# A change to a kernel

A Trainium2 kernel in raw Bass. Each change is traced through the code before it is run; then its result is given, and at the end why.

## The inputs

From the reference program:

~~~python
D_MODEL = 1024
BATCH = 1
SEQ = 256
DEPTH = 1
DEC_BATCH = 1
DEC_SEQ = 1024
PAST_LEN = 128
GLA_HEADS = 4
GLA_DK = D_MODEL // 8
GLA_DV = D_MODEL // 4
GLA_QK_W = GLA_HEADS * GLA_DK
GLA_V_W = GLA_HEADS * GLA_DV
GLA_RANK = 16
GLA_TAU = 16.0
GLA_CHUNK = 64
DILATED_GROUPS = ((128, 1), (512, 4), (2048, 16))
N_GROUPS = len(DILATED_GROUPS)
ATT_HEADS = 4
ATT_HD = 128
ATT_W = N_GROUPS * ATT_HEADS * ATT_HD
ATT_OUT_W = ATT_HEADS * ATT_HD
ATT_QBLOCK = 64
NEG_INF = -1e30
D_FF = 4 * D_MODEL
PLE_DIM = 256
RMS_EPS = 1e-6
IN_SIZES = (GLA_QK_W, GLA_QK_W, GLA_V_W, GLA_V_W, GLA_RANK, GLA_RANK,
            ATT_W, ATT_W, ATT_W, D_MODEL, D_MODEL)
D_IN = sum(IN_SIZES)
kernel_name = "hybrid_gla_dilated_attn_encoder"
_drawn_inputs = setup_inputs
def setup_inputs(seed: int = 0) -> dict:
    key = jax.random.key(seed)
    ks = jax.random.split(key, 24)
    f32 = jnp.float32
    def nrm(k, shape, scale):
        return jax.random.normal(k, shape, f32) * scale
    def gain(k, shape):
        return 1.0 + 0.05 * jax.random.normal(k, shape, f32)
    return {
        "x_prompt": nrm(ks[0], (BATCH, SEQ, D_MODEL), 1.0),
        "x_sample": nrm(ks[1], (DEC_BATCH, DEC_SEQ, D_MODEL), 1.0),
        "p_prompt": nrm(ks[2], (DEPTH, BATCH, SEQ, PLE_DIM), 1.0),
        "p_sample": nrm(ks[3], (DEPTH, DEC_BATCH, DEC_SEQ, PLE_DIM), 1.0),
        "norm_mix_g": gain(ks[4], (D_MODEL,)),
        "w_in": nrm(ks[5], (D_MODEL, D_IN), D_MODEL ** -0.5),
        "gla_wa2_f": nrm(ks[6], (GLA_RANK, GLA_QK_W), GLA_RANK ** -0.5),
        "gla_ba_f": nrm(ks[7], (GLA_QK_W,), 0.1),
        "gla_wa2_b": nrm(ks[8], (GLA_RANK, GLA_QK_W), GLA_RANK ** -0.5),
        "gla_ba_b": nrm(ks[9], (GLA_QK_W,), 0.1),
        "gla_norm_g": gain(ks[10], (GLA_DV,)),
        "attn_qnorm_g": gain(ks[11], (N_GROUPS, ATT_HD)),
        "attn_knorm_g": gain(ks[12], (N_GROUPS, ATT_HD)),
        "w_branch_a": nrm(ks[13], (GLA_V_W, D_MODEL), GLA_V_W ** -0.5),
        "w_branch_b": nrm(ks[14], (ATT_OUT_W, D_MODEL), ATT_OUT_W ** -0.5),
        "w_out": nrm(ks[15], (D_MODEL, D_MODEL), D_MODEL ** -0.5),
        "norm_mlp_g": gain(ks[16], (D_MODEL,)),
        "w_mlp1": nrm(ks[17], (D_MODEL, D_FF), D_MODEL ** -0.5),
        "w_mlp2": nrm(ks[18], (D_FF, D_MODEL), D_FF ** -0.5),
        "norm_ple_g": gain(ks[19], (D_MODEL,)),
        "w_ple_gate": nrm(ks[20], (D_MODEL, D_MODEL), D_MODEL ** -0.5),
        "w_ple_proj": nrm(ks[21], (PLE_DIM, D_MODEL), PLE_DIM ** -0.5),
    }
def setup_inputs(seed=0):
    import zlib
    import numpy as np
    out = dict(_drawn_inputs(seed))
    spreads = {}
    factors = {'gla_ba_f': 5.698,
     'gla_ba_b': 5.756,
     'gla_norm_g': 3.433,
     'attn_qnorm_g': 8.0,
     'attn_knorm_g': 8.0,
     'norm_ple_g': 26.935}
    for name, (base, spread) in spreads.items():
        noise = np.random.default_rng([zlib.crc32(name.encode()), seed]).standard_normal(out[name].shape)
        drawn = base * np.exp(spread * noise) if base else spread * noise
        out[name] = __import__('jax').numpy.asarray(drawn.astype(out[name].dtype))
    for name, factor in factors.items():
        out[name] = (out[name] * factor).astype(out[name].dtype)
    return out
~~~

## The kernel

This version passes the check below. Parts that the changes do not touch are left out, as marked.

~~~python
from contextlib import ExitStack
import concourse.bass as bass
from concourse import mybir
ALU = mybir.AluOpType
ACT = mybir.ActivationFunctionType
F32 = mybir.dt.float32
FR = mybir.dt.float32r
U8 = mybir.dt.uint8
I32 = mybir.dt.int32
P = 128
MAP_BYTES = 212832
EPS = 1e-6
# ... lines 13 to 16 left out
    def value(self):
        self.n += 1
        return self.base + self.n + 1
    def enter(self, i, per):
        self.before, self.per, self.n = self.n, per, 0
# ... lines 22 to 25 left out
def encoder(nc, a, out_p, out_s):
    D = a["x_sample"].shape[2]
    TS, TP = a["x_sample"].shape[1], a["x_prompt"].shape[1]
    T = TS + TP
    KT = D // P
    NT = T // P
# ... lines 32 to 50 left out
    REST = 2 * KT - 3 * H
# ... lines 52 to 59 left out
    with ExitStack() as ctx:
        first = {}
        def sem(name, start=1):
            s = ctx.enter_context(nc.semaphore(name))
            first[s] = start
            return s
        base = (nc.sbuf_base + 31) // 32 * 32
        ctx.enter_context(nc.sbuf_tensor("whole_map", [P, MAP_BYTES // 4], F32))
        ROW = T * 4
# ... lines 69 to 72 left out
        O_WORK = O_RAW + 4096
# ... lines 74 to 81 left out
        work = at("work", [P, 18, T], F32, O_WORK)
# ... lines 83 to 101 left out
        work_r = at("work_r", [P, 18, T], FR, O_WORK)
# ... lines 103 to 111 left out
        op_tiles = [at("op0", [P, 8, 640], FR, O_WORK + 8 * ROW)[:], at("op1", [P, 8, 640], FR, O_WORK + 12 * ROW)[:],
# ... lines 113 to 133 left out
        x_next = at("x_next", [P, T], F32, shared)
# ... lines 135 to 143 left out
        r_bc = at("r_bc", [P, T], F32, pos[0])
# ... lines 145 to 193 left out
        y_s = out_s.rearrange("o t d -> (o t) d")
        y_p = out_p.rearrange("o t d -> (o t) d")
# ... lines 196 to 201 left out
        pool_own, dve_own, act_own = sem("pool_own"), sem("dve_own"), sem("act_own")
        sp_passed, pool_passed, dve_passed = (
            sem("sp_passed"), sem("pool_passed"), sem("dve_passed"))
# ... lines 205 to 211 left out
        g_mix_loaded, x_sumsq_d = sem("g_mix_loaded", 0), sem("x_sumsq_d", 0)
# ... lines 213 to 226 left out
        row_stored = [sem(f"row_stored{j}", 0) for j in range(REST)]
# ... lines 228 to 243 left out
        xn_loaded = [sem("xn_loaded0", 0), sem("xn_loaded1", 0)]
        xt_done, xt_read = sem("xt_done"), sem("xt_read")
        x1_sq, x1_acc, x1_ss, n_ln, n_r, c_copied, op_sum = (
# ... lines 247 to 253 stand in the diff
        STORED = {1: 16, 2: 16, 3: 64, 4: 16 * KT, 5: 64 * H, 6: 64 * H, 7: 48 * H}
        op_loaded, op_high, op_low = [stat_stored, cw_stored, gate_stored, oa_stored], sem("op_high"), sem("op_low")
        OP_LOADED = (16 + 128 * H, 16 + 16 * H, 16 + 48 * H, 16 + 32 * H)
# ... lines 257 to 260 left out
        v_done, v_evac, u2_added = sem("v_done"), sem("v_evac"), sem("u2_added")
# ... lines 262 to 265 left out
        x1_stored = [sem(f"x1_stored{k}", 0) for k in range(2)]
        x1_back = [g_loaded, xn_loaded[0], xn_loaded[1], ob_stored]
        X1_BACK = (32 * KT, 16 * KT, 16 * KT, 16 * H)
        p_loaded, p_tr, p_high, p_low = sem("p_loaded", 0), sem("p_tr"), sem("p_high"), sem("p_low")
        pg_sig, pp_done, y_ready, yt_done, yt_read, y_stored = (
           sem("pg_sig"), sem("pp_done"), sem("y_ready"), sem("yt_done"), sem("yt_read"),
            row_stored[2:4])
        Y_STORED = 16
        last_read, last_stored = g_turned, x_loaded[6:9]
        def seqs(row):
            return row[:, 0:TS], row[:, TS:T]
        def queries(row, g, b):
            s, p = seqs(row)
# ... lines 279 to 287 left out
        def window(g, b):
            if g == 0:
                ln, l0 = (TS, P * b) if b < 8 else (TP, P * (b - 8))
            elif g == 1 and b < 8:
                ln, l0 = TS // 4, P * (b // 4)
# ... lines 293 to 295 left out
        def block_at(g, b):
            return TS // 4 * (b % 4) + P * (b // 4) if g == 1 and b < 8 else P * b
# ... lines 298 to 356 left out
        VALUE_ROWS = tuple(work[:, r, :].rearrange("p (n v) -> p n v", v=DV) for r in (5, 0))
# ... lines 358 to 383 left out
        ROWS_P = (4, 5, 6, 7, 0, 1, 2, 3)
        def gate_row(j):
            return work[:, 8 + j, :]
        def staging(i):
            return stage[:, 2 + i, :]
# ... lines 389 to 413 left out
        def h_half(k, half):
            row = x_next[:] if k == KT - 1 else work[:, k, :]
            return row[:, 640 * half:640 * half + 640].rearrange("p (j n) -> p j n", j=2)
        def x_operand(m, a):
# ... lines 418 to 421 left out
            if m == 5:
                low = x_next_r[:] if a == 3 else work_r[:, 2 * a + 1, :]
                return (work_r[:, 2 * a, 0:640].rearrange("p (j n) -> p j n", j=2),
                        low[:, 640:T].rearrange("p (j n) -> p j n", j=2))
# ... lines 426 to 434 left out
        NAMES = ("s4", "s2", "s3", "c21")
        def kept(i, name):
            return KEPT[i % 2][NAMES.index(name)]
        def leaving(g):
            i, q, m = product(g)
            if i == 0:
                return {3: (("c21", 0),), 5: (("s2", 1),), 6: (("s3", 1), ("s4", 0))}.get(q, ())
            return {1: (("c21", 0),), 3: (("s3", 1),), 5: (("s4", 0),), 6: (("s2", 1),)}.get(q, ())
        def t_row(i, m):
            return (T_ROWS_LAST if i == PAIRS - 1 else T_ROWS)[m]
# ... lines 445 to 451 stand in the diff
            return kg, p, ORDERS[kg][ph]
        def second_at(kg, m, p):
# ... lines 454 to 460 stand in the diff
            return half_row(8 + j, side)
        def gate_operand(o, q):
            m = second(4 * o)[2]
            if m == 1:
                return x_pair(0, q, 0)
            if m in (2, 3):
                return x_pair(4, q, int(m == 3))
            return op_raw_part(o, q)
        def op_turn(o):
            return OP_SLOT[:o + 1].count(OP_SLOT[o])
        def op_high_part(o, q=None):
            t = work_r[:, 8:12, 640:T] if OP_SLOT[o] == 4 else op_tiles[OP_SLOT[o]][:, 0:4, :]
            return t if q is None else t[:, 2 * q:2 * q + 2, :]
        def op_low_part(o, q=None):
            t = work_r[:, 12:16, 0:640] if OP_SLOT[o] == 4 else op_tiles[OP_SLOT[o]][:, 4:8, :]
            return t if q is None else t[:, 2 * q:2 * q + 2, :]
        def op_raw_part(o, q=None):
            t = work[:, 12:16, 0:640] if OP_SLOT[o] == 4 else op_tiles_f[OP_SLOT[o]][:, 4:8, :]
            return t if q is None else t[:, 2 * q:2 * q + 2, :]
# ... lines 480 to 485 left out
        def w2_sums(h):
            n = 0
            for r in range(h + 1):
                kg, p, m = second(r)
                if kg < GROUPS - 1:
                    n += {7: 1, 5: 1, 3: 2}.get(m, 0)
                else:
                    n += {6: 2, 7: 1, 5: 1, 3: 1}.get(m, 0)
# ... lines 494 to 504 left out
        Z_OF = [0, 1, 2, 3, 4, 5, 0, 1, 2, 3, 4, 5, 0, 1, 2, 3, 4, 5]
# ... lines 506 to 510 left out
        def _(sp):
            def load(n, src, width=1024, first=False):
                if not first:
                    sp.wait_ge(w_split, n + 1)
                    sp.sem_inc(sp_passed, 1)
                sp.dma_start(w_raw[:, 0:width].rearrange("p (k n) -> p k n", n=src.shape[2]), src).then_inc(w_loaded, 16)
            for t in range(NT):
                src, row = (x_s, t * P) if t < TS // P else (x_p, t * P - TS)
                sp.dma_start(x_in[:, t, :], src[row:row + P, :]).then_inc(x_loaded[t], 16)
            for dst, name in ((g_mlp, "norm_mlp_g"), (g_ple, "norm_ple_g"), (g_gla, "gla_norm_g")):
                sp.dma_start(dst[:], a[name].rearrange("(k p) -> p k", p=P)).then_inc(const_dma, 16)
            sp.dma_start(g_q[:], a["attn_qnorm_g"].rearrange("g p -> p g")).then_inc(const_dma, 16)
            sp.dma_start(g_k[:], a["attn_knorm_g"].rearrange("g p -> p g")).then_inc(const_dma, 16)
            sp.wait_ge(primed, 2)
            with sp.Fori(0, H) as h:
                n = N_HEAD + h * SLOTS
                cols = []
# ... lines 528 to 545 left out
            for i in range(PAIRS):
                for m in (1, 0):
                    if i:
                        sp.wait_ge(sw_sum, sums_of(7 * i - 1) + 1)
                    elif m:
                        sp.wait_ge(w_split, N_D + 1)
                    else:
                        sp.wait_ge(mm_done, slab_chunks(N_D) + 1)
                    sp.sem_inc(sp_passed, 1)
                    sp.dma_start((w_raw if m else raw_1)[:].rearrange("p (k n) -> p k n", n=P),
                                 w_1[:, :, (2 * i + m) * P:(2 * i + m + 1) * P]).then_inc(raw_loaded[m], 16)
            def load_w2(kg, e, c, signal):
                sp.sem_inc(sp_passed, 1)
                sp.dma_start(w2_raw[:, :, c // 2, e, 0:2 * P], w_2[:, 4 * kg:4 * kg + 4, e, P * c:P * c + 2 * P]).then_inc(signal, 16)
            sp.wait_ge(sp_done, PRODUCTS - 3)
# ... lines 561 to 563 left out
            sp.wait_ge(sp_done, PRODUCTS - 1)
            for pp in range(2):
                load_w2(0, 1, 4 + 2 * pp, odd1_loaded[pp])
            sp.wait_ge(v_done, 3)
            for pp in range(2):
                load_w2(0, 1, 2 * pp, odd0_loaded[pp])
            sp.wait_ge(sw_sum, sums_of(PRODUCTS - 1) + 1)
            load(N_P0, w_pp[:, :, 512:1024])
            for kg in range(1, GROUPS):
                for pp in range(2):
                    sp.wait_ge(vw_low, second_at(kg - 1, 1, 2 * pp + 1) + 2)
                    load_w2(kg, 0, 2 * pp, even_loaded[pp])
                    load_w2(kg, 0, 4 + 2 * pp, even_loaded[pp])
                    load_w2(kg, 1, 4 + 2 * pp, odd1_loaded[pp])
                for pp in range(2):
                    sp.wait_ge(vw_low, second_at(kg - 1, 2, 2 * pp + 1) + 2)
                    load_w2(kg, 1, 2 * pp, odd0_loaded[pp])
            def load_gate(e, c, signal):
                sp.sem_inc(sp_passed, 1)
                sp.dma_start(w2_raw[:, :, c // 2, e, 0:2 * P], w_pg[:, :, e, P * c:P * c + 2 * P]).then_inc(signal, 16)
            for pp in range(2):
                sp.wait_ge(vw_low, second_at(GROUPS - 1, 4, 2 * pp + 1) + 2)
                load_gate(1, 4 + 2 * pp, odd1_loaded[pp])
            for pp in range(2):
                sp.wait_ge(vw_sum, w2_sums(second_at(GROUPS - 1, 5, 2 * pp + 1)) + 1)
                load_gate(0, 2 * pp, even_loaded[pp])
# ... lines 590 to 597 stand in the diff
                if c == 0:
                    sp.wait_ge(last_read, 3)
                else:
                    sp.wait_ge(yt_read, 3 * (KT - 1) + c + 1)
                sp.sem_inc(sp_passed, 1)
                dst, d0 = (y_s, t0) if t0 < TS else (y_p, t0 - TS)
                sp.dma_start(dst[d0:d0 + tw, :].rearrange("(n p) d -> p n d", p=P)[:, :, j_last * P:j_last * P + P],
# ... lines 605 to 610 stand in the diff
            nc.gpsimd.memset(ident[:], 0.0).then_inc(ident_ready, 1)
            pool.wait_ge(ident_ready, 1)
            nc.gpsimd.affine_select(out=ident[:], in_=ident[:], compare_op=ALU.not_equal, fill=1.0, base=0,
# ... lines 614 to 622 left out
            for t0, (by_act, by_dve) in zip(range(0, NT, 2), ((2, 0), (4, 0), (5, 1), (6, 2), (7, 3))):
# ... lines 624 to 626 left out
                nc.gpsimd.tensor_scalar(rx[:, t0:t0 + 2], ssx[:, t0:t0 + 2], 1.0 / D, EPS, ALU.mult, ALU.add).then_inc(pool_own, 1)
                pool.wait_ge(pool_own, own.value())
                nc.gpsimd.tensor_tensor(rx[:, t0:t0 + 2], rx[:, t0:t0 + 2], half[:, 0:2], ALU.pow).then_inc(x_r, 1)
                if t0 >= 8:
                    pool.wait_ge(x_r, t0 // 2 + 1)
                    for t in (t0, t0 + 1):
                        nc.gpsimd.tensor_scalar(x_in[:, t, :], x_in[:, t, :], rx[:, t:t + 1], None, ALU.mult).then_inc(x_norm_p, 1)
# ... lines 634 to 645 left out
            def distance(first):
# ... lines 647 to 649 left out
                nc.gpsimd.tensor_scalar(neg, iot, -1.0, None, ALU.mult).then_inc(pool_own, 1)
# ... lines 651 to 790 left out
            def load_x(j, e):
# ... lines 792 to 798 left out
                dst = x_row(e).rearrange("p (n d) -> p n d", d=P)
                cols = bass.ds(j * (2 * P) + e * P, P)
# ... lines 801 to 808 left out
            for t in range(KT):
                if t < KT - 2:
# ... lines 811 to 813 left out
                    dst = x_row(e).rearrange("p (n d) -> p n d", d=P)
                    cols = slice((t + 2) * P, (t + 3) * P)
# ... lines 816 to 888 left out
            for e in range(2):
                dst = work[:, 16 + e, :].rearrange("p (n d) -> p n d", d=P)
                for src, n0, n1 in ((p_s, 0, TS // P), (p_p, TS // P, NT)):
                    pool.dma_start(dst[:, n0:n1, :], src.rearrange("(n p) d -> p n d", p=P)[:, :, e * P:e * P + P]
                                   ).then_inc(p_loaded, 16)
            for o in range(4, 7 * GROUPS):
# ... lines 895 to 928 stand in the diff
                if c == 0:
                    pe.wait_ge(w_split, n + 2)
# ... lines 931 to 1214 left out
            def s_product(g):
# ... lines 1216 to 1234 left out
                if i == 1 and m in (1, 7, 6):
                    pe.wait_ge(xs_low, X_LOWS.index((m, 3)) + 2)
                if unsplit(g):
                    for a in range(4):
                        pe.wait_ge(xs_sum, X_SUMS.index((m, a)) + 2)
# ... lines 1240 to 1242 left out
                elif i == 0:
                    for a in range(4):
                        pe.wait_ge(xs_low, X_LOWS.index((m, a)) + 2)
# ... lines 1246 to 1268 left out
            def transposed_p(i):
                if i == 0:
                    pe.wait_ge(p_loaded, 64)
                for q in range(4):
                    e, m = divmod(4 * i + q, NT)
                    mm = nc.tensor.transpose(bank[i][:, q * P:q * P + P], work[:, 16 + e, m * P:m * P + P], ident[:])
                mm.then_inc(p_tr, 1)
            def v_product(h):
                kg, p, m = second(h)
# ... lines 1278 to 1289 stand in the diff
                    j, r, _ = product(PRODUCTS - 4 + h)
                    pe.wait_ge(s_copied, 3 * j + min(r + 1, 3) + 1)
# ... lines 1292 to 1298 stand in the diff
                        wh, wl = w[:, 0, a * P:a * P + P], w[:, 1, a * P:a * P + P]
                        xh, xl = hi[:, a, 320 * j:320 * j + 320], lo[:, a, 320 * j:320 * j + 320]
                        nc.tensor.matmul(out, wh, xh, start=opens and a == 0, stop=False, skip_group_check=True)
                        nc.tensor.matmul(out, wh, xl, start=False, stop=False, skip_group_check=True)
                        mm = nc.tensor.matmul(out, wl, xh, start=False, stop=a == 3, skip_group_check=True)
# ... lines 1304 to 1316 stand in the diff
                    transposed_p(0)
                    transposed_p(1)
                if h == second_at(GROUPS, 3, 2):
                    pe.wait_ge(v_evac, gate_evac(3, 1))
                    transposed_p(2)
                    transposed_p(3)
            pe.wait_ge(v_evac, gate_evac(3, 2))
            transposed_p(4)
            def transposed_y(i, c):
                t0, tw = CHUNKS[c]
                pe.wait_ge(y_ready, 3 * i + c + 2)
                if i == 0:
                    pe.wait_ge(v_evac, gate_evac(3, 3))
                elif i < KT - 1:
                    pe.wait_ge(yt_read, 3 * (i - 1) + c + 2)
                elif c == 2:
                    pe.wait_ge(yt_read, 3 * (i - 1) + 2)
                for q in range(tw // P):
                    mm = nc.tensor.transpose(bank[y_bank(i, c)][:, q * P:q * P + P],
                                             gate_row(ROWS_P[i])[:, t0 + q * P:t0 + q * P + P], ident[:])
# ... lines 1337 to 1353 left out
        def _(act):
# ... lines 1355 to 1516 left out
            with act.Fori(0, H) as h:
                own.enter(h, 5)
                for tick in range(24 * SLOTS + 1):
                    t, r = divmod(tick, 24)
                    if tick in T_VALUES:
# ... lines 1522 to 1532 left out
                        for part in ((tiles[:1], tiles[1:]) if b == 2 else (tiles,)):
                            v0 = DV * (part[0] - tiles[0])
                            dst = VALUE_ROWS[part[0] // 5][:, part[0] % 5:part[0] % 5 + len(part), :]
                            A(dst, bank[V_BANK[b]][:, v0:v0 + DV * len(part)].rearrange("p (n v) -> p n v", v=DV), ACT.Copy).then_inc(evac, 1)
                    elif tick % 8 == 0 and tick and not T_V < tick <= T_V + 48:
# ... lines 1538 to 1556 left out
                        dst, src = work[:, Z_OF[tt], t0:t0 + tw], bank[c][:, 0:tw]
                        if 3 <= tt < 9:
                            dst = by_residue(work[:, Z_OF[tt], :], tt // 3, c)
                            src = src.rearrange("p (l r) -> p r l", r=dst.shape[1])
                        parts = ((dst, src),)
                        if tt in (2, 5):
                            by = (lambda v: v) if tt == 2 else (lambda v: v.rearrange("p (l r) -> p r l", r=4))
# ... lines 1564 to 1646 left out
            def scaled(k, c0, c1):
                dst = x_next[:] if k == KT - 1 else work[:, k, :]
# ... lines 1649 to 1675 left out
            for c, (t0, tw) in enumerate(CHUNKS):
                act.wait_ge(mm_done, slab_chunks(N_D - 1) + c + 2)
                A(work[:, KT - 1, t0:t0 + tw], bank[c][:, 0:tw], ACT.Copy).then_inc(evac, 1)
                act.wait_ge(evac, slab_chunks(N_D - 1) + c + 2)
                A(work[:, 16, t0:t0 + tw], work[:, KT - 1, t0:t0 + tw], ACT.Square).then_inc(x1_sq, 1)
# ... lines 1681 to 1699 left out
            def root_part(c, of):
# ... lines 1701 to 1704 left out
                A(r_bc[:, t0:t0 + tw], bank[of][:, 0:tw], ACT.Ln, bias=eps[:], scale=1.0 / D).then_inc(root_read, 1)
            def v_weight_high(h):
                kg, p, m = second(h)
# ... lines 1708 to 1714 stand in the diff
                    if h < 3:
                        act.wait_ge(sp_done, PRODUCTS + h - 1)
                    else:
                        act.wait_ge(v_done, h - 1)
                    src = w2_single(m, p)
                else:
                    act.wait_ge(vw_sum, w2_sums(h) + 1)
                    if w2_kept(kg, m):
                        act.wait_ge(v_done, h - 1)
# ... lines 1724 to 1727 left out
            def op_high_made(o, q):
                act.wait_ge(op_loaded[OP_SLOT[o]], OP_LOADED[OP_SLOT[o]] + 16 * op_turn(o))
                A(op_high_part(o, q), op_raw_part(o, q), ACT.Copy).then_inc(op_high, 1)
            left = 0
            for g in range(PRODUCTS + 1):
# ... lines 1733 to 1737 left out
                if g == 2:
                    root_part(2, 6)
                    act.wait_ge(root_read, 4)
                    A(r_bc[:], r_bc[:], ACT.Exp, scale=-0.5).then_inc(n_r, 1)
# ... lines 1742 to 1750 left out
                if g:
                    for name, side in leaving(g - 1):
                        left += 1
                        act.wait_ge(s_final, left + 1)
                        row = kept(product(g - 1)[0], name)
                        A(row, row, ACT.Square).then_inc(s_square, 1)
# ... lines 1757 to 1759 left out
            def root_of(c):
                t0, tw = CHUNKS[c]
                A(r_bc[:, t0:t0 + tw], bank[c][:, 0:tw], ACT.Ln, bias=eps[:], scale=1.0 / D).then_inc(n_ln, 1)
# ... lines 1763 to 1765 left out
            def square(q):
                k = SQ_ROWS[q]
                if q == 0:
                    act.wait_ge(u2_added, len(U2_ADDS) + 1)
                if q in (1, 2):
                    act.wait_ge(v_done, 4 * (7 * GROUPS - 6) + 1)
                if q >= 4:
# ... lines 1773 to 1780 stand in the diff
                    if upper:
                        act.wait_ge(odd1_loaded[pp] if e else a21_loaded, LOADED + (16 * GROUPS + 16 if e else 32))
                    else:
                        act.wait_ge(odd0_loaded[pp] if e else even_loaded[pp], LOADED + 16 * GROUPS * (1 if e else 2) + 16)
                for f in range(4):
                    w = w2_raw[:, f, 2 * upper:2 * upper + 2, e, 0:2 * P]
                    A(w, w, ACT.Copy, scale=g_ple[:, 4 * e + f:4 * e + f + 1]).then_inc(w_scaled, 1)
            def gate_high_made(o, q):
                m = second(4 * o)[2]
                if m == 1:
                    act.wait_ge(v_evac, second_at(GROUPS - 1, 2, 2 * q + 1) + 2)
                    act.wait_ge(v_done, 4 * (o - 3) + 5)
                elif m == 2:
                    act.wait_ge(v_evac, second_at(GROUPS - 1, 4, 2 * q + 1) + 2)
                    act.wait_ge(v_done, 4 * (o - 3) + 5)
# ... lines 1796 to 1830 stand in the diff
                o, q = h // 4 + 1, h % 4
                if o == 1:
                    for q in {1: (0, 1)}.get(h, ()):
                        op_high_made(o, q)
                elif q < 2 and o < 7 * GROUPS:
                    op_high_made(o, q)
                elif q < 2 and o < 7 * GROUPS + 7 and o != 33:
# ... lines 1838 to 1862 stand in the diff
                if g == 27:
                    act.wait_ge(v_done, GATES - 3 + 2)
                    split_high(N_P0, w_slot(N_P0))
                    p_high_part(2)
                    p_high_part(3)
                if 22 <= h - TAIL < 26:
                    p = h - TAIL - 22
                    act.wait_ge(v_evac, second_at(GROUPS - 1, 5, p) + 2)
# ... lines 1871 to 1878 stand in the diff
                t0, tw = CHUNKS[c]
                act.wait_ge(yt_done, 3 * i + c + 2)
                A(staging(i)[:, t0:t0 + tw], bank[y_bank(i, c)][:, 0:tw], ACT.Copy).then_inc(yt_read, 1)
# ... lines 1882 to 1887 left out
        def _(dve):
            v_ = nc.vector
            own = Chain()
            def split_low(n, slot, width=1024):
                dve.wait_ge(w_high, n + 2)
                v_.tensor_tensor(w_lo[:, slot, 0:width], w_raw[:, 0:width], w_hi[:, slot, 0:width].bitcast(F32),
                                 ALU.subtract).then_inc(w_split, 1)
# ... lines 1895 to 1899 left out
            def squares(t, before):
# ... lines 1901 to 1903 left out
                v_.tensor_tensor_reduce(out=x_sq2[:], in0=x_in[:, t, :], in1=x_in[:, t, :], scale=1.0, scalar=0.0,
                                        op0=ALU.mult, op1=ALU.add, accum_out=ssx[:, t:t + 1]).then_inc(x_sumsq_d, 1)
            def normed_x(g):
                dve.wait_ge(x_r, g + 1)
                for t in (2 * g, 2 * g + 1):
                    v_.tensor_scalar(x_in[:, t, :], x_in[:, t, :], rx[:, t:t + 1], None, ALU.mult).then_inc(x_norm, 1)
            def x_lows(c, k0, k1):
                t0, tw = CHUNKS[c]
                for k in range(k0, k1):
                    q = c * KT + k
                    dve.wait_ge(x_high, q + 1)
                    v_.scalar_tensor_tensor(out=act_lo[:, k, t0:t0 + tw], in0=bank[3 + q % 5][:, 0:tw],
                                            scalar=g_mix[:, k:k + 1], in1=act_hi[:, k, t0:t0 + tw].bitcast(F32),
                                            op0=ALU.mult, op1=ALU.subtract).then_inc(x_low, 1)
# ... lines 1918 to 2022 left out
            def gla_steps(h, tick):
# ... lines 2024 to 2137 left out
                if 0 <= j < NT:
                    if at_ == 1:
                        for d in range(2):
# ... lines 2141 to 2147 left out
                            after, before = state[:, d, 1 - j % 2, :], state[:, d, j % 2, :]
# ... lines 2149 to 2263 left out
            def weight_low(g):
# ... lines 2265 to 2268 left out
                if len(parts) == 1:
                    by = lambda t: t.rearrange("p (a n) -> p a n", n=P)
# ... lines 2271 to 2273 left out
            def squares_added(t):
                n = N_C2 + t
                split_low(n + 1, (n + 1) % 2)
                row = work[:, t, :]
# ... lines 2278 to 2315 left out
            def added(g):
# ... lines 2317 to 2320 left out
                s4, s2, s3, c21 = (kept(i, name).rearrange("p (j n) -> p j n", j=2) for name in NAMES)
# ... lines 2322 to 2373 left out
            def v_weight_sum(h):
# ... lines 2375 to 2378 left out
                into = ring_f[ring_of(h)][:].rearrange("p (a n) -> p a n", n=P)
# ... lines 2380 to 2413 left out
            def v_weight_low(h):
                kg, p, m = second(h)
                w = ring[ring_of(h)]
                by = lambda t: t.rearrange("p (a n) -> p a n", n=P)
# ... lines 2418 to 2429 left out
            def v_evacuated(h):
                kg, p, m = second(h)
                src = banks[:, 2 * p:2 * p + 2, 0:320]
                by = lambda t: t.rearrange("p (j n) -> p j n", j=2)
# ... lines 2434 to 2441 left out
                row, side = x_quadrant(m, p)
# ... lines 2443 to 2449 left out
                if kg == GROUPS - 1 and m in (4, 5, 3):
                    dve.wait_ge(u2_added, U2_ADDS.index((row, side)) + 2)
                x = half_row(row, side)
                v_.tensor_tensor(by(x), src, by(x), ALU.add).then_inc(v_evac, 1)
            def u2_into(q):
                row, side = U2_ADDS[q]
                p = row % 4
                dve.wait_ge(v_evac, second_at(GROUPS - 1, 7 if 4 <= q < 8 else 1, p) + 2)
                x = half_row(row, side)
                v_.tensor_tensor(x, x, u2(p), ALU.add).then_inc(u2_added, 1)
            for g in range(PRODUCTS + 1):
# ... lines 2461 to 2481 left out
                for q in {11: (0, 1), 12: (2,), 13: (3,)}.get(g, ()):
# ... lines 2483 to 2491 left out
            def p_low_part(i):
                dve.wait_ge(p_high, i + 2)
                cols = slice(512 * i, 512 * i + 512)
                v_.tensor_tensor(p_lo[:].rearrange("p a t -> p (a t)")[:, cols], bank[i][:],
                                 p_hi[:].rearrange("p a t -> p (a t)")[:, cols].bitcast(F32),
                                 ALU.subtract).then_inc(p_low, 1)
# ... lines 2498 to 2560 stand in the diff
                    p_low_part(4)
                if h + 2 < GATES:
# ... lines 2563 to 2569 stand in the diff
                o, q = (h - 1) // 4 + 1, (h - 1) % 4
                if h and q < 2 and o < 7 * GROUPS:
                    op_low_made(o, q)
                for q in {3: (0, 1), 4: (2,), 7: (3,)}.get(h, ()):
# ... lines 2574 to 2576 left out
                if 25 <= h - TAIL < 28:
                    square_added(h - TAIL - 24)
                for i in GATE_SUMS.get(g, ()):
# ... lines 2580 to 2585 stand in the diff
                if g == 27:
                    dve.wait_ge(v_done, GATES - 2 + 2)
# ... lines 2588 to 2602 stand in the diff
                    v_.tensor_tensor(row, bank[c][:, 0:tw], row, ALU.mult).then_inc(pp_mul, 1)
                    dve.wait_ge(pp_mul, 3 * i + c + 2)
                    v_.tensor_tensor(row, xres[:, j, t0:t0 + tw], row, ALU.add).then_inc(y_ready, 1)
            dve.wait_ge(v_done, GATES + 1)
            dve.wait_ge(yt_done, 3 * (KT - 1) + 2)
            v_.tensor_copy(staging(KT - 1)[:, 0:512], bank[y_bank(KT - 1, 0)][:]).then_inc(last_read, 1)
# ... lines 2609 to 2628 left out
~~~

## The check

Each version is built for the chip and then run in the instruction-level simulator with its race detector on. The run must end, and the outputs must be finite and agree with the reference within bounds. A version can fail by a data race, a semaphore race, a deadlock, NaN or inf, wrong values, a read of memory that it has not written, or a refusal by the build. The simulator fills memory that was never written with NaN and refuses most reads of bytes that still belong to an earlier tile. The race detector takes semaphore waits and drains, with what follows from them, as order. Queue order serves between TensorE's matmuls and transposes, except in the row-tile case below; on another engine it does not order a compute instruction's write after an earlier compute instruction's read, whatever the distance. It also counts as data races, when nothing orders them, two engines on one PSUM bank and 32-partition quadrant, reads included; two matmuls from different row tiles of one tiling mode into one bank and quadrant; and two Pool instructions in which different Q7 cores both read or both write the same 16 partitions, the cores being counted from each operand's start partition. A wait on an engine's compute instruction covers its earlier compute instructions. Most reads of SBUF or PSUM bytes last written under another tensor's name are refused, padding included.

## Change 1, to the kernel above

~~~diff
--- before.py
+++ after.py
@@ -247,7 +247,6 @@
             sem("x1_sq"), sem("x1_acc"), sem("x1_ss"), sem("n_ln"), sem("n_r"), sem("c_copied"), sem("op_sum"))
         root_read = sem("root_read")
         pp_mul, w_scaled, sq_ple, acc_ple = sem("pp_mul"), sem("w_scaled"), sem("sq_ple"), sem("acc_ple")
-        gate_r = sem("gate_r")
         h_ready, xs_sum, xs_high, xs_low = sem("h_ready"), sem("xs_sum"), sem("xs_high"), sem("xs_low")
         t_sum = sem("t_sum")
         op_stored = {1: row_stored[0], 2: row_stored[1], 3: ob_loaded, 4: oa_loaded, 5: head_loaded, 6: cst_loaded, 7: wb_loaded}
@@ -445,7 +444,7 @@
         GROUPS = PAIRS // 4
         SECOND = 28 * GROUPS
         GATES = SECOND + 28
-        ORDERS = ((7, 4, 5, 3, 6, 1, 2),) * (GROUPS - 1) + ((6, 1, 2, 7, 4, 5, 3), (1, 2, 6, 4, 5, 7, 3))
+        ORDERS = ((7, 4, 5, 3, 6, 1, 2),) * (GROUPS - 1) + ((6, 1, 2, 7, 4, 5, 3), (2, 1, 6, 7, 4, 5, 3))
         def second(h):
             kg, r = divmod(h, 28)
             ph, p = divmod(r, 4)
@@ -454,7 +453,12 @@
             return 28 * kg + 4 * ORDERS[kg].index(m) + p
         OP_SLOT = [o % 4 for o in range(7 * GROUPS - 3)] + [2, 3, 0] + [2, 3, 4, 2, 3, 2, 3]
         def gate_evac(m, p):
-            return second_at(GROUPS, m, p) - 8 + 2
+            return SECOND + 4 * (1, 5, 3).index(m) + p + 2
+        def gate_copy(m, p):
+            return 4 * (2, 6, 7, 4).index(m) + p + 2
+        GATE_ROOTS = ((0, 0), (1, 0), (2, 0), (3, 0), (4, 0), (5, 0), (4, 1), (6, 0), (5, 1), (7, 0), (6, 1), (7, 1),
+                      (0, 1), (1, 1), (2, 1), (3, 1))
+        SUMS = 12
         def x_pair(k0, q, side):
             return xres[:, k0 + 2 * q:k0 + 2 * q + 2, 640 * side:640 * side + 640]
         def gate_half(j, side):
@@ -590,8 +594,17 @@
             for pp in range(2):
                 sp.wait_ge(vw_sum, w2_sums(second_at(GROUPS - 1, 3, 2 * pp + 1)) + 1)
                 load_gate(1, 2 * pp, odd0_loaded[pp])
+            for pp in range(2):
                 load_gate(0, 4 + 2 * pp, a21_loaded)
             load(N_P1, w_pp[:, :, 0:512])
+            for i in range(1, KT - 1, 2):
+                sp.wait_ge(yt_read, 3 * i + 4)
+                sp.sem_inc(sp_passed, 1)
+                src = staging(i).rearrange("p (n d) -> p n d", d=P)
+                cols = slice(ROWS_P[i] * P, ROWS_P[i] * P + P)
+                for dst, n0, n1 in ((y_s, 0, TS // P), (y_p, TS // P, NT)):
+                    sp.dma_start(dst.rearrange("(n p) d -> p n d", p=P)[:, :, cols], src[:, n0:n1, :]
+                                 ).then_inc(y_stored[1], 16)
             j_last = ROWS_P[KT - 1]
             last = staging(KT - 1).rearrange("p (n d) -> p n d", d=P)
             for c, (t0, tw) in enumerate(CHUNKS):
@@ -605,6 +618,7 @@
                              last[:, t0 // P:(t0 + tw) // P, :]).then_inc(last_stored[c], 16)
             for c in range(3):
                 sp.wait_ge(last_stored[c], 32)
+            sp.wait_ge(y_stored[1], Y_STORED + 32 * (KT // 2 - 1))
         @block.gpsimd
         def _(pool):
             own = Chain()
@@ -895,34 +909,16 @@
                 before = max(r for r in range(o) if OP_SLOT[r] == OP_SLOT[o])
                 pool.wait_ge(v_done, 4 * before + 5)
                 load_operand(o)
-            for q in range(4, KT):
-                pool.wait_ge(sq_ple, q + 2)
-                pool.sem_inc(pool_passed, 1)
-                pool.wait_ge(acc_ple, q)
-                nc.gpsimd.tensor_tensor(x_next[:], x_next[:], work[:, 10 + q % 2, :], ALU.add).then_inc(acc_ple, 1)
-            def rooted(j, side):
-                g = gate_half(j, side)
-                nc.gpsimd.tensor_tensor(g, g, r_bc[:, 640 * side:640 * side + 640], ALU.mult).then_inc(gate_r, 1)
-            pool.wait_ge(n_r, 3)
-            pool.sem_inc(pool_passed, 1)
-            for p in range(4):
-                pool.wait_ge(c_copied, 4 + p + 2)
-                rooted(p, 0)
-            for p in range(4):
-                pool.wait_ge(v_evac, gate_evac(7, p))
-                rooted(4 + p, 1)
-                rooted(4 + p, 0)
-            for i in range(KT - 1):
+            for i in range(0, KT - 1, 2):
                 pool.wait_ge(yt_read, 3 * i + 4)
                 pool.sem_inc(pool_passed, 1)
                 src = staging(i).rearrange("p (n d) -> p n d", d=P)
                 cols = slice(ROWS_P[i] * P, ROWS_P[i] * P + P)
                 for dst, n0, n1 in ((y_s, 0, TS // P), (y_p, TS // P, NT)):
                     pool.dma_start(dst.rearrange("(n p) d -> p n d", p=P)[:, :, cols], src[:, n0:n1, :]
-                                   ).then_inc(y_stored[i % 2], 16)
-            for e in range(2):
-                pool.wait_ge(y_stored[e], Y_STORED + 32 * (KT // 2 - e))
-                pool.sem_inc(pool_passed, 1)
+                                   ).then_inc(y_stored[0], 16)
+            pool.wait_ge(y_stored[0], Y_STORED + 32 * (KT // 2))
+            pool.sem_inc(pool_passed, 1)
         @block.tensor
         def _(pe):
             def ready(n, c):
@@ -1278,12 +1274,12 @@
                 o = h // 4
                 pe.wait_ge(vw_low, h + 2)
                 pe.wait_ge(op_low, 2 * o + 3)
-                if kg == GROUPS and m in (2, 6):
-                    pe.wait_ge(c_copied, (4 if m == 6 else 0) + p + 2)
-                elif kg == GROUPS and m != 1:
-                    pe.wait_ge(v_evac, gate_evac(*reversed(second(h - 4)[1:])))
-                    if m == 4 and p < 2:
+                if kg == GROUPS and m in (1, 7, 4, 5):
+                    pe.wait_ge(c_copied, gate_copy({1: 2, 7: 6, 4: 7, 5: 4}[m], p))
+                    if m == 5 and p < 2:
                         pe.wait_ge(n_ln, 3 + p)
+                elif kg == GROUPS and m in (6, 3):
+                    pe.wait_ge(v_evac, gate_evac({6: 1, 3: 5}[m], p))
                 elif h >= 4:
                     pe.wait_ge(v_evac, h - 4 + 2)
                 else:
@@ -1292,7 +1288,7 @@
                     pe.wait_ge(s_evac, 6 * j + r + 1)
                 w = ring[ring_of(h)]
                 hi, lo = op_high_part(o), op_low_part(o)
-                opens = m != 2 if kg == GROUPS else m in (7, 5, 6, 1)
+                opens = m in ((2, 1, 5) if kg == GROUPS else (7, 5, 6, 1))
                 for j in range(2):
                     out = bank[2 * p + j][:, 0:320]
                     for a in range(4):
@@ -1304,13 +1300,13 @@
                 mm.then_inc(v_done, 1)
             for h in range(GATES):
                 v_product(h)
-                if h == second_at(GROUPS, 6, 1):
+                if h == second_at(GROUPS, 4, 1):
                     pe.wait_ge(acc_ple, KT)
-                    pe.wait_ge(v_evac, gate_evac(6, 0))
+                    pe.wait_ge(c_copied, gate_copy(4, 0))
                     column_sum(0, x_next)
                     column_sum(1, x_next).then_inc(x1_ss, 1)
-                if h == second_at(GROUPS, 6, 2):
-                    pe.wait_ge(v_evac, gate_evac(6, 1))
+                if h == second_at(GROUPS, 4, 2):
+                    pe.wait_ge(c_copied, gate_copy(4, 1))
                     column_sum(2, x_next).then_inc(x1_ss, 1)
                 if h == second_at(GROUPS, 3, 1):
                     pe.wait_ge(v_evac, gate_evac(3, 0))
@@ -1708,7 +1704,7 @@
                 w = ring[ring_of(h)]
                 if m in (1, 2, 4):
                     if kg == GROUPS:
-                        act.wait_ge(w_scaled, {1: 4, 2: 8, 4: 16}[m] + 1)
+                        act.wait_ge(w_scaled, {2: 4, 1: 8, 4: 16}[m] + 1)
                     else:
                         act.wait_ge({1: even_loaded, 2: odd0_loaded, 4: odd1_loaded}[m][p // 2],
                                     LOADED + 16 * (kg + 1) * (2 if m == 1 else 1))
@@ -1773,8 +1769,8 @@
                     act.wait_ge(v_evac, second_at(GROUPS - 1, 3, k) + 2)
                     act.wait_ge(v_done, SECOND + 1)
                 if q >= 3:
-                    act.wait_ge(acc_ple, q - 1)
-                into = x_next[:] if q == 0 else work[:, 12 + (q - 1) % 2, :] if q < 4 else work[:, 10 + q % 2, :]
+                    act.wait_ge(acc_ple, q if q > 4 else q - 1)
+                into = x_next[:] if q == 0 else work[:, 12 + (q - 1) % 2, :] if q < 4 else r_bc[:]
                 A(into, xres[:, k, :], ACT.Square).then_inc(sq_ple, 1)
             def weights_scaled(e, upper):
                 for pp in range(2):
@@ -1796,35 +1792,33 @@
                 elif m == 3:
                     act.wait_ge(v_done, 4 * (o - 2) + 5)
                 else:
-                    act.wait_ge(op_sum, {6: 2 * q + 2, 4: 5 + q, 5: 7 + q, 7: 9 + q}[m] + 1)
+                    act.wait_ge(op_sum, {6: 2 * q + 2, 7: 5 + q, 4: 8 + 2 * q, 5: 11 + q}[m] + 1)
                     if m == 6:
-                        act.wait_ge(acc_ple, KT)
+                        act.wait_ge(acc_ple, 4)
                 A(op_high_part(o, q), gate_operand(o, q), ACT.Copy).then_inc(op_high, 1)
             def gate_copied(h):
                 kg, p, m = second(h)
                 act.wait_ge(v_done, h + 2)
-                if m == 1:
-                    act.wait_ge(acc_ple, 4)
-                else:
-                    act.wait_ge(acc_ple, KT)
-                dst = gate_half(4 + p, 1) if m == 1 else gate_half(p, 0)
+                if m == 7:
+                    act.wait_ge(op_sum, 10 + 1)
+                dst = {2: gate_half(p, 0), 6: gate_half(p, 1), 7: gate_half(4 + p, 1), 4: gate_half(4 + p, 0)}[m]
                 A(dst.rearrange("p (j n) -> p j n", j=2), banks[:, 2 * p:2 * p + 2, 0:320], ACT.Copy).then_inc(c_copied, 1)
-            def gate_sigmoid(j, side, after, count):
-                act.wait_ge(after, count)
-                g = gate_half(j, side)
+            def gate_sigmoid(i):
+                act.wait_ge(op_sum, SUMS + i + 2)
+                g = gate_half(*GATE_ROOTS[i])
                 A(g, g, ACT.Sigmoid).then_inc(pg_sig, 1)
             TAIL = SECOND - 28
             for h in range(GATES):
                 g = h - SECOND
                 if g == -3:
+                    weights_scaled(1, 0)
+                if g == 0:
                     weights_scaled(0, 0)
-                if g == 1:
-                    weights_scaled(1, 0)
+                if g == 2:
+                    weights_scaled(1, 1)
                 if g == 3:
-                    weights_scaled(1, 1)
-                if g == 4:
                     weights_scaled(0, 1)
-                if 1 <= g <= 8:
+                if g > 0 and second(h - 1)[2] in (2, 6, 7, 4):
                     gate_copied(h - 1)
                 if h + 2 < GATES:
                     v_weight_high(h + 2)
@@ -1838,25 +1832,24 @@
                     gate_high_made(o, q)
                 if g in (17, 18):
                     gate_high_made(33, g - 17)
-                if 0 <= g < 4:
-                    square(4 + g)
-                if g == 10:
+                if g in (1, 8, 12, 14):
+                    square({1: 4, 8: 5, 12: 6, 14: 7}[g])
+                if g == 18:
                     act.wait_ge(x1_ss, 5)
                     act.wait_ge(n_r, 2)
                     root_of(0)
                     root_of(1)
-                if g == 11:
+                if g == 19:
                     act.wait_ge(x1_ss, 6)
                     root_of(2)
                     act.wait_ge(n_ln, 4)
                     A(r_bc[:], r_bc[:], ACT.Exp, scale=-0.5).then_inc(n_r, 1)
-                if 15 <= g < 19:
-                    gate_sigmoid(g - 15, 0, gate_r, g - 15 + 2)
-                if 24 <= g:
-                    for side in (1, 0):
-                        gate_sigmoid(4 + g - 24, side, gate_r, 4 + 2 * (g - 24) + (1 - side) + 2)
+                if 21 <= g < 24:
+                    gate_sigmoid(g - 21)
+                for i in {24: (3, 4), 25: (5, 6), 26: (7, 8), 27: (9, 10)}.get(g, ()):
+                    gate_sigmoid(i)
                 if g == 26:
-                    act.wait_ge(v_done, second_at(GROUPS, 7, 3) + 2)
+                    act.wait_ge(v_done, second_at(GROUPS, 5, 3) + 2)
                     act.wait_ge(vw_low, GATES + 1)
                     p_high_part(0)
                     p_high_part(1)
@@ -1871,8 +1864,8 @@
                     act.wait_ge(u2_added, 4 + p + 2)
                     square(p)
             p_high_part(4)
-            for p in range(4):
-                gate_sigmoid(p, 1, op_sum, 10 + p + 2)
+            for i in range(11, 16):
+                gate_sigmoid(i)
             split_high(N_P1, w_slot(N_P1))
             act.wait_ge(v_done, GATES + 1)
             def y_out(i, c):
@@ -2498,63 +2491,73 @@
             def square_added(q):
                 dve.wait_ge(acc_ple, q)
                 dve.wait_ge(sq_ple, q + 2)
-                v_.tensor_tensor(x_next[:], x_next[:], work[:, 12 + (q - 1) % 2, :], ALU.add).then_inc(acc_ple, 1)
+                v_.tensor_tensor(x_next[:], x_next[:], work[:, 12 + (q - 1) % 2, :] if q < 4 else r_bc[:], ALU.add).then_inc(acc_ple, 1)
             def gate_sum(out, in0, in1, op, after=0):
                 if after:
                     dve.wait_ge(op_sum, after + 1)
                 v_.tensor_tensor(out, in0, in1, op).then_inc(op_sum, 1)
             def gate_sums(i):
-                m, q = ((6, 0), (6, 0), (6, 1), (6, 1), (4, 0), (4, 1), (5, 0), (5, 1), (7, 0), (7, 1))[i]
+                m, q = ((6, 0), (6, 0), (6, 1), (6, 1), (7, 0), (7, 1), (4, 0), (4, 0), (4, 1), (4, 1), (5, 0), (5, 1))[i]
                 o = 7 * GROUPS + ORDERS[GROUPS].index(m)
                 raw = op_raw_part(o, q)
+                outer = 7 * GROUPS + ORDERS[GROUPS].index(6)
                 if i in (0, 2):
                     dve.wait_ge(acc_ple, 4)
                     dve.wait_ge(v_evac, second_at(GROUPS - 1, 3, 2 * q + 1) + 2)
                     gate_sum(raw, x_pair(4, q, 1), x_pair(0, q, 1), ALU.subtract)
                 elif i in (1, 3):
                     gate_sum(raw, raw, x_pair(0, q, 0), ALU.add, i)
-                elif m == 4:
+                elif m == 7:
+                    dve.wait_ge(v_done, second_at(GROUPS, 2, 3) + 2)
+                    gate_sum(raw, x_pair(4, q, 1), x_pair(0, q, 1), ALU.subtract)
+                elif i in (6, 8):
                     dve.wait_ge(v_done, second_at(GROUPS, 1, 3) + 2)
-                    gate_sum(raw, x_pair(4, q, 0), op_raw_part(o - 1, q), ALU.subtract, 2 * q + 2)
-                elif m == 5:
-                    dve.wait_ge(v_done, second_at(GROUPS, 2, 3) + 2)
+                    dve.wait_ge(op_high, 2 * outer + q + 2)
+                    gate_sum(raw, x_pair(4, q, 0), op_high_part(outer, q).bitcast(F32), ALU.subtract)
+                elif i in (7, 9):
+                    dve.wait_ge(op_low, 2 * outer + q + 2)
+                    gate_sum(raw, raw, op_raw_part(outer, q), ALU.subtract, i)
+                else:
+                    dve.wait_ge(v_done, second_at(GROUPS, 7, 3) + 2)
                     gate_sum(raw, x_pair(0, q, 1), x_pair(0, q, 0), ALU.subtract)
+            def gate_rooted(i):
+                j, side = GATE_ROOTS[i]
+                if (j, side) == (0, 0):
+                    dve.wait_ge(n_r, 3)
+                if side == 0:
+                    if j < 4:
+                        dve.wait_ge(v_evac, gate_evac(1, j))
+                    else:
+                        dve.wait_ge(c_copied, gate_copy(4, j - 4))
                 else:
-                    dve.wait_ge(v_done, second_at(GROUPS, 4, 3) + 2)
-                    gate_sum(raw, x_pair(4, q, 1), x_pair(0, q, 1), ALU.subtract)
+                    dve.wait_ge(v_evac, gate_evac(5 if j >= 4 else 3, j % 4))
+                row = gate_half(j, side)
+                gate_sum(row, row, r_bc[:, 640 * side:640 * side + 640], ALU.mult)
             def gate_low_made(o, q):
                 dve.wait_ge(op_high, 2 * o + q + 2)
-                if second(4 * o)[2] == 6:
-                    dve.wait_ge(op_sum, 5 + q + 1)
                 v_.tensor_tensor(op_low_part(o, q), gate_operand(o, q), op_high_part(o, q).bitcast(F32), ALU.subtract
                                  ).then_inc(op_low, 1)
             def gate_evacuated(h):
                 kg, p, m = second(h)
                 by = lambda t: t.rearrange("p (j n) -> p j n", j=2)
                 src = banks[:, 2 * p:2 * p + 2, 0:320]
-                c12, c21, c22 = by(gate_half(p, 1)), by(gate_half(4 + p, 0)), by(gate_half(4 + p, 1))
+                c11, c12, c22 = by(gate_half(p, 0)), by(gate_half(p, 1)), by(gate_half(4 + p, 1))
                 dve.wait_ge(v_done, h + 2)
-                if m == 6:
-                    dve.wait_ge(c_copied, p + 2)
+                if m == 1:
+                    dve.wait_ge(c_copied, gate_copy(2, p))
+                    v_.tensor_tensor(c11, src, c11, ALU.add).then_inc(v_evac, 1)
+                if m == 5:
+                    dve.wait_ge(c_copied, gate_copy(7, p))
                     v_.tensor_tensor(c22, src, c22, ALU.add).then_inc(v_evac, 1)
-                if m == 4:
-                    dve.wait_ge(v_evac, gate_evac(6, p))
-                    v_.tensor_tensor(c21, src, c22, ALU.add).then_inc(v_evac, 1)
-                if m == 5:
-                    dve.wait_ge(v_evac, gate_evac(6, p))
-                    v_.tensor_tensor(c12, src, c22, ALU.add).then_inc(v_evac, 1)
-                if m == 7:
-                    dve.wait_ge(v_evac, gate_evac(5, p))
-                    v_.tensor_tensor(c21, src, c21, ALU.add).then_inc(dve_own, 1)
-                    dve.wait_ge(dve_own, own.value())
-                    v_.tensor_tensor(c22, src, c12, ALU.add).then_inc(v_evac, 1)
                 if m == 3:
-                    dve.wait_ge(v_evac, gate_evac(7, p))
+                    dve.wait_ge(c_copied, gate_copy(6, p))
                     v_.tensor_tensor(c12, src, c12, ALU.add).then_inc(v_evac, 1)
             TAIL = SECOND - 28
-            GATE_SUMS = {1: (0,), 2: (1,), 3: (2,), 4: (3,), 5: (4,), 6: (5,), 9: (6,), 10: (7,), 16: (8, 9)}
-            GATE_LOWS = {-3: (28, 0), -2: (28, 1), 1: (29, 0), 2: (29, 1), 6: (30, 0), 7: (30, 1), 9: (31, 0), 10: (31, 1),
+            GATE_SUMS = {0: (0, 1), 2: (2,), 3: (3,), 4: (4, 5), 11: (6, 7), 12: (8, 9), 16: (10, 11)}
+            GATE_LOWS = {-3: (28, 0), -2: (28, 1), 1: (29, 0), 2: (29, 1), 5: (30, 0), 6: (30, 1), 9: (31, 0), 10: (31, 1),
                          13: (32, 0), 14: (32, 1), 18: (33, 0), 19: (33, 1), 21: (34, 0), 22: (34, 1)}
+            ROOTED = {20: (0,), 21: (1,), 22: (2,), 23: (3, 4), 24: (5, 6), 25: (7, 8), 26: (9, 10), 27: (11,)}
+            SQUARED = {3: 4, 10: 5, 14: 6, 15: 7}
             for h in range(GATES + 1):
                 g = h - SECOND
                 if g == 28:
@@ -2563,7 +2566,7 @@
                     v_weight_sum(h + 2)
                 if 0 < h <= SECOND:
                     v_evacuated(h - 1)
-                if h - 1 >= second_at(GROUPS, 6, 0):
+                if h > SECOND and second(h - 1)[2] in (1, 5, 3):
                     gate_evacuated(h - 1)
                 if h + 2 < GATES:
                     v_weight_low(h + 2)
@@ -2580,6 +2583,10 @@
                     gate_sums(i)
                 if g in GATE_LOWS:
                     gate_low_made(*GATE_LOWS[g])
+                if g in SQUARED:
+                    square_added(SQUARED[g])
+                for i in ROOTED.get(g, ()):
+                    gate_rooted(i)
                 if g == 26:
                     p_low_part(0)
                     p_low_part(1)
@@ -2588,15 +2595,12 @@
                     split_low(N_P0, w_slot(N_P0))
                     p_low_part(2)
                     p_low_part(3)
-            dve.wait_ge(n_r, 3)
-            for p in range(4):
-                dve.wait_ge(v_evac, gate_evac(3, p))
-                row = gate_half(p, 1)
-                v_.tensor_tensor(row, row, r_bc[:, 640:T], ALU.mult).then_inc(op_sum, 1)
+            for i in range(12, 16):
+                gate_rooted(i)
             dve.wait_ge(v_done, GATES + 1)
             split_low(N_P1, w_slot(N_P1))
             for i, j in enumerate(ROWS_P):
-                dve.wait_ge(pg_sig, (6 + 2 * (j - 4) if j >= 4 else 13 + j) + 1)
+                dve.wait_ge(pg_sig, max(GATE_ROOTS.index((j, 0)), GATE_ROOTS.index((j, 1))) + 2)
                 for c, (t0, tw) in enumerate(CHUNKS):
                     row = gate_row(j)[:, t0:t0 + tw]
                     dve.wait_ge(pp_done, 3 * i + c + 2)
~~~

### Trace

1. The diff in order.
- `gate_r` goes. `ORDERS[GROUPS]` becomes (2,1,6,7,4,5,3). `gate_evac` is renumbered; `gate_copy`, `GATE_ROOTS` and `SUMS` are new.
- SP: the odd0 gate loads come before the a21 loads, and SP stores odd `i` on `y_stored[1]`.
- Pool: squares and rooting are removed; it stores even `i` on `y_stored[0]`.
- PE: waits, `opens` and the place of the column sums change.
- ACT: `w_scaled` counts, squares 4 to 7 into `r_bc`, copies of products 2, 6, 7, 4 into gate quadrants, sigmoids through `op_sum`.
- DVE: sums reordered, `gate_rooted` and later square additions added, `gate_evacuated` only for 1, 5, 3.

2. Sizes. D_FF = 4096 and the printed slab loads of 2P columns fit PAIRS = 16, so GROUPS = 4, SECOND = 112, GATES = 140. With g = h - 112: product 2 is g 0-3, 1 is 4-7, 6 is 8-11, 7 is 12-15, 4 is 16-19, 5 is 20-23, 3 is 24-27. `OP_SLOT` ends in `[2, 3, 4, 2, 3, 2, 3]`, so operands 28..34 use slots 2,3,4,2,3,2,3. Operand 30 (m = 6) is in slot 4 for any GROUPS.

3. Is the algebra kept? The old code gave c11 = 1+2, c12 = 1+6+5+3, c21 = 1+6+4+7, c22 = 1+6+5+7. New: 2 opens and is copied to c11; 1 opens and is added to c11. Product 6 accumulates on 1 (copied to c12), 7 on that (c22), 4 on that (c21). Product 5 opens and is added to c22; 3 accumulates on 5 and is added to c12. All four sums agree, and `opens = m in (2, 1, 5)` matches.

4. Do the PE bank waits cover each reader? Product 1 waits `gate_copy(2,p)` = p+2; 6 waits `gate_evac(1,p)` = 114+p; 7, 4 and 5 wait on the copies of 6, 7 and 4; 3 waits `gate_evac(5,p)` = 118+p. Evacuations 0..111 leave `v_evac` at 113, so 1's first gives 114. Banks 0-2 used by the column sums are guarded by `gate_copy(4,0)`, `gate_copy(4,1)`, and by `n_ln` 3+p before product 5. The bank side holds.

5. Could ACT stall at g = -3 in `weights_scaled(1, 0)`? It needs both odd0 loads, hence `vw_sum` up to h = 111, which DVE issues at its own g = -3, ahead of `v_weight_low`. DVE's g = -4 pass needs `vw_high` of h = 110, which ACT gave at its g = -4. No printed wait makes a cycle; the inside of `v_weight_sum` is left out. Scale counts: m=2 needs 5 (4 done), m=1 needs 9 (8 done by g = 0), m=4 needs 17 (all done at g = 3).

6. Where do the new copies land, and is that memory still read? `gate_half(j, side)` is `half_row(8 + j, side)`. The body of `half_row` is left out, but rooting multiplies it by `r_bc[:, 640 * side:...]`, and the y stage consumes it, after the sigmoid, as `gate_row(j)` = `work[:, 8 + j, :]`. So `gate_half(p, 1)` is work row 8+p, columns 640:1280. Slot 4's high part is `work_r[:, 8:12, 640:T]`: the same bytes for p = 0..3. Its raw and low part is rows 12:16, columns 0:640, equal to `gate_half(4+p, 0)`.

7. First trip, m = 6, p = 0. At ACT g = 9, `gate_copied(120)` waits `v_done` 122, which is product h = 120 only. Its one further wait is `if m == 7`, so it does not apply. The copy then writes work row 8, columns 640:1280.
PE's next product, h = 121 (m = 6, p = 1), takes `hi = op_high_part(30)` and reads `hi[:, a, 320 * j:...]` for a = 0..3; a = 0 is row 8, columns 640:1280. PE waits for `vw_low` 123, `op_low` 63 and `v_evac` 115. None waits for the copy, and the copy does not wait for h = 121. The accesses are unordered. In the middle trip, p = 1 writes row 9 while h = 122 and 123 still need it. Only p = 3, after h = 123, is clear of PE.

8. Does any earlier ACT instruction at g = 9 force later PE progress? The preceding copies are of product 2. `gate_high_made(31, 1)` follows the copy and waits on `op_sum`. The wait on `v_done` 4*(o-3)+5 belongs to m = 1 and 2. Square 5 at g = 8 waits on `acc_ple`. None reaches `v_done` 123, so nothing closes the gap.

9. Second reader of the same bytes: DVE `gate_sums(6)` at g = 11 and `gate_sums(8)` at g = 12 read `op_high_part(outer, q).bitcast(F32)`, waiting on `v_done` of product 1, on `op_high` and on `op_sum`, not on `c_copied`. The m = 6 copy has no wait on those sums either. The `op_sum` 11 wait is attached to m = 7, whose target, rows 12-15 at columns 640:1280, is neither part of slot 4. So the T4 operand could also be built from overwritten rows. The old order wrote `gate_half(p, 1)` only at product 5, after product 6 had ended.

10. Other quadrants. Product 2's copies and 1's additions go to rows 8-11, columns 0:640, outside slot 4. Product 4's copy goes to slot 4's low area at g = 17 or later; PE's product 6 is done, and the last T4 sum preceded `op_high` of operand 32, which product 4 needed. That one is ordered.

11. Operand counts. `op_sum` after sum i is i+2: operand 30 waits 3 and 5, operand 31 waits 6 and 7, operand 32 waits 9 and 11, operand 33 waits 12 and 13. Each matches its sum. `gate_rooted(i)` gives 14+i = `SUMS + i + 2`.

12. Squares in `r_bc`: square 5 waits `acc_ple` 5, reached after square 4 was added; 6 and 7 follow suit. After square 7 `acc_ple` is 8 = KT, which PE awaits. What else lives at `pos[0]` is left out. Stores: Pool waits for four rows (128) and SP for three (96), matching i = 0,2,4,6 and 1,3,5. `GATE_ROOTS` lets both halves of a row finish before `pg_sig` admits it.

13. Weighing. Counts, banks and stores hold on the printed lines. The copy of product 6 into `gate_half(p, 1)` is a write by ACT over the TensorE operand that the next three products read, with no ordering wait either way. Tight double use of rows 8-11 would also spoil values, but the race detector meets the unordered pair first. The forecast is a data race on the high part of slot 4 in SBUF.

Verdict before the run: it fails with a data race (chance of passing: 5 in 100).

### Result

The version failed with a data race.

~~~text
RaceCondition: Single-core race (core 0)
WRITE(work_54) without proper synchronization with prior op READ(work_r_70) which is PE instruction #14175, but this WRITE is only synchronized with PE instructions through #14172.
Prior Instruction I-16966 :  PE Matmult out=[dt.float32@banks_set+1024:[[4096, 128], [1, 320]]] in=[dt.float32r@work_r_70_set+10880:[[23040, 128], [1, 320]], dt.float32r@ring0_72_set+512:[[1024, 128], [1, 128]]] start_tensor_calc=False stop_tensor_calc=False tile_size=(128, 128) tile_position=(0, 0) 
Current Instruction I-20370 : ACT Activation wait:S[v_done]>=122 out=[dt.float32@work_54_set+10880:[[23040, 128], [1, 640]]] in=[dt.float32@banks_set:[[4096, 128], [512, 2], [1, 320]], 0, 1, 0] func=ActivationFunctionType.Copy  update:S[c_copied]++1
~~~

## Trying a fix

Steps 7 and 9 found it: the ACT write into `work_54`, wait `v_done` 122, is not ordered after PE read #14175 of `work_r_70`. Copies need product 123 and sum 9, from positions that cannot deadlock. Sum 7 also reads `work_r` bytes under `work`'s name.

~~~diff
--- before.py
+++ after.py
@@ -1800,5 +1800,6 @@
                 kg, p, m = second(h)
                 act.wait_ge(v_done, h + 2)
-                if m == 7:
+                if m == 6:
+                    act.wait_ge(v_done, second_at(GROUPS, 6, 3) + 2)
                     act.wait_ge(op_sum, 10 + 1)
                 dst = {2: gate_half(p, 0), 6: gate_half(p, 1), 7: gate_half(4 + p, 1), 4: gate_half(4 + p, 0)}[m]
@@ -1819,6 +1820,9 @@
                 if g == 3:
                     weights_scaled(0, 1)
-                if g > 0 and second(h - 1)[2] in (2, 6, 7, 4):
+                if g > 0 and second(h - 1)[2] in (2, 7, 4):
                     gate_copied(h - 1)
+                if g == 12:
+                    for p in range(4):
+                        gate_copied(second_at(GROUPS, 6, p))
                 if h + 2 < GATES:
                     v_weight_high(h + 2)
@@ -2517,5 +2521,5 @@
                 elif i in (7, 9):
                     dve.wait_ge(op_low, 2 * outer + q + 2)
-                    gate_sum(raw, raw, op_raw_part(outer, q), ALU.subtract, i)
+                    gate_sum(raw, raw, op_low_part(outer, q).bitcast(F32), ALU.subtract, i)
                 else:
                     dve.wait_ge(v_done, second_at(GROUPS, 7, 3) + 2)
@@ -2554,5 +2558,5 @@
                     v_.tensor_tensor(c12, src, c12, ALU.add).then_inc(v_evac, 1)
             TAIL = SECOND - 28
-            GATE_SUMS = {0: (0, 1), 2: (2,), 3: (3,), 4: (4, 5), 11: (6, 7), 12: (8, 9), 16: (10, 11)}
+            GATE_SUMS = {0: (0, 1), 2: (2,), 3: (3,), 4: (4, 5), 11: (6, 7, 8, 9), 16: (10, 11)}
             GATE_LOWS = {-3: (28, 0), -2: (28, 1), 1: (29, 0), 2: (29, 1), 5: (30, 0), 6: (30, 1), 9: (31, 0), 10: (31, 1),
                          13: (32, 0), 14: (32, 1), 18: (33, 0), 19: (33, 1), 21: (34, 0), 22: (34, 1)}
~~~

All four copies now follow PE's last product 6 (`v_done` 125) and sum 9 (`op_sum` 11). ACT issues them at g = 12, after the weights of products 123 to 125; DVE reaches sum 9 at g = 11 without needing them, so no cycle shows. `c_copied` keeps its order. The remaining risk is a hidden fault after g = 9, in the left-out weight sums or in the new rooting and stores; it leaves the odds moderately good. Chance of passing: 75 in 100.

The patched version stopped with an error in the simulator.

~~~text
RuntimeError: Attempt to update semaphore #169 row_stored3 but it's being used by a software dma
~~~

### A second try, on top of the first

The run no longer reports the race between product 6 and its copies; the first fault is gone and one that it hid now shows. The message says that `row_stored3`, semaphore #169, was to be updated while a software DMA uses it. `y_stored` is `row_stored[2:4]`, so `y_stored[1]` is `row_stored3`. The old kernel stored output rows on it only from Pool, and `Y_STORED = 16` shows an increment made before them, likely a Pool DMA in the left-out lines. The change moved the odd stores to `sp.dma_start`, which is a hardware-generated DMA, and kept that semaphore. The SP stores need a semaphore that no Pool DMA increments. A fresh one starting at 0 takes the place `gate_r` freed and carries no old counts; SP then waits for three rows of two DMAs, 96. Pool's `y_stored[0]` and SP's `last_stored` keep their issuer.

~~~diff
--- before.py
+++ after.py
@@ -269,5 +269,5 @@
         pg_sig, pp_done, y_ready, yt_done, yt_read, y_stored = (
            sem("pg_sig"), sem("pp_done"), sem("y_ready"), sem("yt_done"), sem("yt_read"),
-            row_stored[2:4])
+            [row_stored[2], sem("y_odd_stored", 0)])
         Y_STORED = 16
         last_read, last_stored = g_turned, x_loaded[6:9]
@@ -619,5 +619,5 @@
             for c in range(3):
                 sp.wait_ge(last_stored[c], 32)
-            sp.wait_ge(y_stored[1], Y_STORED + 32 * (KT // 2 - 1))
+            sp.wait_ge(y_stored[1], 32 * (KT // 2 - 1))
         @block.gpsimd
         def _(pool):
~~~

Only SP increments the new semaphore: two DMAs of 16 for each of i = 1, 3, 5 give 96, the count SP waits for. The semaphore total stays that of the old kernel, since `gate_r` went. Pool still reaches 144 on `y_stored[0]`. A left-out line that names `y_stored[1]` would be a risk, and the final values have not yet been compared; the gate part seems to have run without a reported race. Chance of passing: 83 in 100.

The patched version passed the check.

The run confirms that the patched version passes; it was not run on a chip. The patch cures the fault: the copies follow product 123 and every read of slot 4. "Copies need product 123 and sum 9" goes too far: sum 8 (`op_sum` 10) is the last reader of the bytes they write. Copying during product 6 is given up. That `row_stored3` had an earlier Pool DMA is inferred from the message and `Y_STORED = 16`; the line that issues it is left out. The change to `op_low_part` was not tested alone.

## Why change 1 failed

The deciding rule is the check's: only semaphore waits and drains order ACT against PE. The Trainium skill's overview calls unsynchronised concurrent access a real hazard between independent engines, so a chip could compute from overwritten operands (not run). Before the change, product 6 had no copy into these rows.

The second fault has the simulator's rule: a semaphore in use by a software DMA refuses a hardware DMA's update. No run shows what a chip would do with it. Before the change, Pool issued the stores of both parities.

The trace in hindsight. The forecast was right, and by the right cause. Step 9 is false where it has sums 6 and 8 waiting "on `op_sum`": they call `gate_sum` without `after`, and of sums 6 to 9 only 7 and 9 wait on it. The second reader named there is real on the lines.

Step 12 checked the counts of the stores, 128 and 96, but not which engine had used the semaphore. The first try kept that fault, and its run showed it. So the words of step 13 that the stores hold are true of the counts only.

The trace also passed over the tensor names, which steps 9 to 11 do not check. Sums 7 and 9 wait for `op_low`, then read `op_raw_part(outer, q)` under `work`, though those bytes were last written under `work_r`. The check refuses such a read, and the patched version reads them through `op_low_part`; no run shows this fault. The overlap in step 6 rested on a left-out `half_row`; the message's 10880 settles it.

To carry over. When products are reordered so that a result is copied out earlier, compare the copy's target rows and columns with every operand slot, and require the copy to be ordered after every reader of those bytes, the later products and the sums of other engines included, not only after the product being copied. When a DMA moves to another engine, check what kind of DMA its semaphore has served.
